# A change to a kernel

A Trainium2 kernel in raw Bass. Each change is traced through the code before it is run; then its result is given, and at the end why.

## The inputs

From the reference program:

~~~python
D_MODEL = 1024
BATCH = 1
SEQ = 256
DEPTH = 2
N_A_LAYERS = DEPTH // 2
N_B_LAYERS = DEPTH - N_A_LAYERS
HEAD_DIM = 64
N_HEADS_A = D_MODEL // HEAD_DIM
WIDTH_A = N_HEADS_A * HEAD_DIM
DECAY_LORA = 64
ICLR_LORA = 64
N_HEADS_B = D_MODEL // HEAD_DIM
WIDTH_B = N_HEADS_B * HEAD_DIM
MOBA_BLOCK = 256
MOBA_TOPK = 3
QUERY_CHUNK = 16
ROPE_THETA = 500000.0
ROPE_DIM = HEAD_DIM // 4
RMS_EPS = 1e-6
GN_EPS = 64e-5
NEG = -1e30
DEPTH_2 = 1
N_META = 16
EPS = 1e-6
BLOCK = 128
D_RNN = D_MODEL
RG_BLOCKS = 8
RG_BS = D_RNN // RG_BLOCKS
CONV_W = 4
RG_C = 8.0
MLA_HEADS = 16
Q_LORA = 384
KV_LORA = 256
QK_NOPE = 64
QK_ROPE = 32
V_DIM = 64
ROPE_BASE = 10000.0
PEER_HEADS = 8
PEER_NKEYS = 128
PEER_EXPERTS = PEER_NKEYS * PEER_NKEYS
PEER_QDIM = 256
PEER_TOPK = 16
IN_SIZES = (D_RNN, D_RNN, Q_LORA, KV_LORA, QK_ROPE, D_MODEL, D_MODEL)
IN_SPLITS = tuple(int(s) for s in np.cumsum(IN_SIZES)[:-1])
D_IN = int(sum(IN_SIZES))
_drawn_inputs = setup_inputs
def setup_inputs(seed=0):
    out = dict(first_inputs(seed))
    for name, value in second_inputs(seed + 1).items():
        if name != "x":
            out[name + "_2"] = value
    return out
def setup_inputs(seed=0):
    import zlib
    import numpy as np
    out = dict(_drawn_inputs(seed))
    spreads = {}
    factors = {'gn_w_a': 3.192,
     'gn_b_a': 3.029,
     'norm_kv': 5.745,
     'k_norm': 6.43,
     'norm_b': 5.958,
     'q_norm_b': 8.0,
     'norm1_g_2': 15.472,
     'rg_ba_2': 64.0,
     'rg_bx_2': 64.0,
     'q_norm_g_2': 34.015,
     'kv_norm_g_2': 41.901,
     'norm2_g_2': 121.979,
     'final_g_2': 183.979,
     'conv_b_2': 8.0}
    for name, (base, spread) in spreads.items():
        noise = np.random.default_rng([zlib.crc32(name.encode()), seed]).standard_normal(out[name].shape)
        drawn = base * np.exp(spread * noise) if base else spread * noise
        out[name] = jnp.asarray(drawn.astype(out[name].dtype))
    for name, factor in factors.items():
        out[name] = (out[name] * factor).astype(out[name].dtype)
    return out
~~~

## The kernel

This version passes the check below. Parts that the changes do not touch are left out, as marked.

~~~python
from contextlib import ExitStack
import numpy as np
import concourse.bass as bass
from concourse import mybir
F32 = mybir.dt.float32
U32 = mybir.dt.uint32
ALU = mybir.AluOpType
ACT = mybir.ActivationFunctionType
AX = mybir.AxisListType
P = 128
D = 1024
KT = D // P
T = 256
NM = 16
S = NM + T
TT = T // P
H = 16
HD = 64
# ... lines 19 to 23 left out
HP = 8
NK = 128
TOPK = 16
MLA_SCALE = float((64 + 32) ** -0.5)
# ... lines 28 to 31 left out
def weight_slots():
# ... lines 33 to 45 left out
    out += [(("qn", m), QT * P) for m in range(KT)]
    out += [(("qr", m), 2 * QT * P) for m in range(H // 4)]
    out += [(("gr", m), SLOT) for m in range(KT)]
    for m in range(KT):
        out += [(("rnn", m), SLOT), (("gx", m), SLOT)]
    for m in range(KT):
        out += [(("att", m), SLOT), (("ga", m), SLOT)]
    out += [(("mix", m), SLOT) for m in range(KT)]
# ... lines 54 to 62 stand in the diff
    CONST_AT[_name] = (_at, _width)
    _at += _width
CONST_N = _at
VEC_WIDTHS = [
    ("norm_a", KT), ("mu", 6 * KT), ("norm_kv", KT), ("norm_b", KT), ("k_norm", 1), ("q_norm", 1), ("norm1", KT),
    ("conv_w", 4 * KT), ("conv_b", KT), ("rg_ba", KT), ("rg_bx", KT), ("lam", KT), ("q_norm_g", QT),
    ("kv_norm_g", CT), ("norm2", KT),
]
# ... lines 71 to 75 left out
ROWS = ["kk", "ka", "rk", "gn_w", "gn_b", "final_g"]
def constants():
    c = np.zeros((P, CONST_N), np.float32)
    def put(name, a):
        at, width = CONST_AT[name]
        c[:, at:at + width] = np.asarray(a, np.float32).reshape(P, width)
    i = np.arange(P)
    put("ident", np.eye(P))
    put("ones", np.ones((P, P)))
    put("headones", (i[:, None] // HD) == (i[None, :] // HD))
# ... lines 86 to 90 left out
    put("rotate", rot)
    w, mid = -np.exp(-0.5), P // 2 - 1
    upto_mid = (i <= mid)[:, None].astype(float)
    put("cum_in", w * ((i[:, None] <= i[None, :]) - upto_mid))
    put("cum_ex", w * ((i[:, None] < i[None, :]) - upto_mid))
    put("carry", np.stack([w * (i > mid), w * (i <= mid)], 1))
# ... lines 97 to 119 left out
    put("iota", np.tile(np.arange(TOPK), (P, 1)))
# ... lines 121 to 169 left out
class Signal:
    def __init__(self, handle):
        self.handle, self.count = handle, 0
    def up(self):
        self.count += 1
        return self.handle, 1
    def dma(self):
        self.count += 16
        return self.handle, 16
class Core:
    def __init__(self, nc, ctx):
        self.nc, self.ctx = nc, ctx
        self.arena_width = 16 * 2048
# ... lines 183 to 185 left out
        self.banks = [ctx.enter_context(nc.psum_tensor(f"bank{i}", [P, 512], F32)) for i in range(8)]
# ... lines 187 to 197 left out
    def sem(self, name):
        return self.ctx.enter_context(self.nc.semaphore(name))
    def counted(self, name):
        return Signal(self.sem(name))
    def sbuf(self, name, width):
        return self.ctx.enter_context(self.nc.sbuf_tensor(name, [P, width], F32))
# ... lines 204 to 215 left out
    def filled(self, eng, key):
        b, n = self.bank_at[key]
        eng.wait_ge(self.bank_full[b].handle, n)
        return self.banks[b]
# ... lines 220 to 232 left out
        handle, one = self.weights_used.up()
        self.slot_freed[self.slot_no[key]] = (handle, self.weights_used.count)
        return handle, one
    def load_weights(self, sp, stream, upto):
        while self.slots_issued < min(upto, len(self.slots)):
            n = self.slots_issued
            if n >= RING:
                sp.wait_ge(*self.slot_freed[n - RING])
# ... lines 241 to 243 left out
            sp.dma_start(self.ring[n % RING][:, 0:width], src).then_inc(self.slot_loaded[n % RING], 16)
            self.slots_issued += 1
    def link(self, eng, name, ins):
        chain = self.chain[name]
        ins.then_inc(*chain.up())
        eng.wait_ge(chain.handle, chain.count)
# ... lines 250 to 255 left out
        at, w = CONST_AT[name]
# ... lines 257 to 260 left out
        at = VEC_AT[name][0] + n
        return g.vec[:, at:at + 1]
    return column
def time_mix(nc, core, g):
    claim, full, filled, free, copied, link = core.claim, core.full, core.filled, core.free, core.copied, core.link
    cst, vec, rows, small = cst_of(g), vec_of(g), g.rows, g.small
# ... lines 267 to 270 left out
    K, V, R, G, SIG, A, KK, tmp = (unit[6 + i] for i in range(8))
    squares = tiles(unit[13], T)
# ... lines 273 to 284 left out
    carry = small[:, 0:KT]
    key_norm, bonus, mean, inv_dev = (small[:, 32 * i:32 * i + 32] for i in range(1, 5))
# ... lines 287 to 291 left out
        at = (h % 2) * 512 + (h // 2) * HD
# ... lines 293 to 295 left out
    def sig(name):
        return core.counted("a_" + name)
# ... lines 298 to 302 left out
    with nc.Block() as block:
        @block.tensor
        def _(pe):
# ... lines 306 to 309 left out
                mm = nc.tensor.matmul(bank[:, 0:T], cst("ones"), squares[:, j, :], start=j == 0, stop=j == KT - 1)
# ... lines 311 to 331 left out
            def project(n, name):
                pe.wait_ge(mixed.handle, 2 * KT + n + 1)
                for half in range(2):
                    banks = [claim(pe, (name, t, half)) for t in range(TT)]
# ... lines 336 to 362 left out
                    mm = nc.tensor.matmul(bank[:, j:j + 1], tok(SIG, t)[:, j * P:(j + 1) * P], cst("carry", t, t + 1),
                                          start=t == 0, stop=t == 1)
            mm.then_inc(*full("carry"))
# ... lines 366 to 374 left out
                            mm = nc.tensor.transpose(bank[:, i * P:(i + 1) * P], tok(src, t)[:, j * P:(j + 1) * P], cst("ident"))
# ... lines 376 to 478 left out
                        mm = nc.tensor.transpose(bank[:, i * P:(i + 1) * P], tok(A, t)[:, j * P:(j + 1) * P], cst("ident"))
# ... lines 480 to 491 left out
        def _(act):
            for n in range(2):
                at = slice(n * KT // 2, (n + 1) * KT // 2)
                act.wait_ge(g.x_loaded[n].handle, 16)
                nc.scalar.activation(squares[:, at, :], x[:, at, :], ACT.Square).then_inc(*squared.up())
            act.wait_ge(g.eps_set.handle, 1)
            bank = filled(act, "ss_a")
            nc.scalar.activation(rstd, bank[:, 0:T], ACT.Sqrt, bias=g.eps[:, 0:1], scale=1.0 / D).then_inc(*free("ss_a"))
# ... lines 500 to 517 left out
            nc.scalar.activation(key_norm, key_norm, ACT.Sqrt).then_inc(*norms.up())
            for t in range(TT):
                for half in range(2):
# ... lines 521 to 523 left out
                    nc.scalar.activation(tok(Ei, t)[:, at], bank[:, :], ACT.Exp, scale=-1.0).then_inc(*free(("cum_in", t, half)))
            for t in range(TT):
                for half in range(2):
                    at = slice(half * 512, (half + 1) * 512)
                    bank = filled(act, ("cum_ex", t, half))
                    nc.scalar.activation(tok(Ep, t)[:, at], bank[:, :], ACT.Exp).then_inc(*free(("cum_ex", t, half)))
            bank = filled(act, "carry")
            nc.scalar.activation(carry, bank[:, 0:KT], ACT.Exp).then_inc(*free("carry"))
# ... lines 532 to 542 left out
            def square_y(t):
                act.wait_ge(centred.handle, t + 1)
                nc.scalar.activation(y_squares[t], tok(A, t), ACT.Square).then_inc(*y_squared.up())
            def deviate(t):
                act.wait_ge(variance.handle, t + 1)
                nc.scalar.activation(inv_dev[:, 16 * t:16 * t + 16], inv_dev[:, 16 * t:16 * t + 16], ACT.Sqrt,
                                     bias=g.eps[:, 1:2], scale=1.0 / HD).then_inc(*deviation.up())
            def identity(dst):
                nc.scalar.activation(dst, cst("ident").unsqueeze(1).to_broadcast([P, H, P]), ACT.Copy).then_inc(*identity_set.up())
# ... lines 552 to 590 left out
            for m in range(KT):
                copied(act, ("out_a", m))
                nc.scalar.activation(tiles(unit[15], T)[:, m, :], x[:, m, :], ACT.Square).then_inc(*g.squared_b.up())
        @block.vector
        def _(dve):
            def lk(ins):
                link(dve, "dve", ins)
# ... lines 598 to 605 left out
            for n in range(4):
                at = slice(2 * n, 2 * n + 2)
                ins = nc.vector.tensor_tensor(xx[:, at, 1:T], hn[:, at, 0:T - 1], hn[:, at, 1:T], ALU.subtract)
                if n == 0:
                    lk(ins)
                    for j in range(2):
                        nc.vector.scalar_tensor_tensor(out=mix["w"][:, j, :], in0=xx[:, j, :], scalar=vec("mu", KT + j),
                                                       in1=hn[:, j, :], op0=ALU.mult, op1=ALU.add).then_inc(*mixed.up())
# ... lines 614 to 633 left out
            nc.vector.tensor_reduce(key_norm, tiles(tmp, HD), AX.X, ALU.add).then_inc(*key_squares.up())
# ... lines 635 to 691 left out
            def finish_y(t):
# ... lines 693 to 697 left out
                nc.vector.tensor_tensor(y, y, tok(K, t), ALU.add).then_inc(*y_ready.up())
            def level(name, lev):
                return cst(name, lev * P, (lev + 1) * P).bitcast(U32).unsqueeze(1).to_broadcast([P, 4, P])
            for c in range(TT):
                if c == 1:
                    filled(dve, ("y", 0, 1))
                for grp in range(4):
                    for i in range(4):
                        key = ("ll", c, group[grp][i])
                        bank = filled(dve, key)
                        nc.vector.tensor_tensor(LL[grp][:, i, :], bank[:, :], cst("tri"), ALU.mult).then_inc(*free(key))
# ... lines 709 to 747 left out
            for m in range(KT):
                key = ("out_a", m)
                bank = filled(dve, key)
                nc.vector.tensor_tensor(x[:, m, :], x[:, m, :], bank[:, 0:T], ALU.add).then_inc(*free(key))
        @block.gpsimd
        def _(pool):
            nc.gpsimd.memset(g.eps[:, 0:1], RMS_EPS)
            nc.gpsimd.memset(g.eps[:, 1:2], GN_EPS).then_inc(*g.eps_set.up())
# ... lines 756 to 760 left out
            for n in range(2):
                pool.dma_start(rows[n], g.row(3 + n)).then_inc(*g.rows_reloaded.dma())
        @block.sync
        def _(sp):
            for n in range(2):
                at = slice(n * KT * S // 2, (n + 1) * KT * S // 2)
                sp.dma_start(g.res[:, at], g.res_in[:, at]).then_inc(*g.x_loaded[n].dma())
            first = 2 * P
            sp.dma_start(g.cst[:, 0:first], g.cst_in[:, 0:first]).then_inc(*g.ones_loaded.dma())
            sp.dma_start(g.vec, g.vec_in).then_inc(*g.vec_loaded.dma())
            core.load_weights(sp, g.stream, 1)
            sp.dma_start(lora2[0:LORA + 1, :], g.low2_in).then_inc(*g.lora_loaded.dma())
            core.load_weights(sp, g.stream, RING)
            sp.dma_start(g.cst[:, first:], g.cst_in[:, first:]).then_inc(*g.cst_loaded.dma())
            for n in range(3):
                sp.dma_start(rows[n], g.row(n)).then_inc(*g.rows_loaded.dma())
            core.load_weights(sp, g.stream, core.slot_no[("out_a", KT - 1)] + 1 + RING)
def moba(nc, core, g):
    claim, full, filled, free, copied, link = core.claim, core.full, core.filled, core.free, core.copied, core.link
    cst, vec = cst_of(g), vec_of(g)
# ... lines 781 to 783 left out
    squares, xn = tiles(unit[15], T), {"kb": tiles(unit[0], T), "qb": tiles(unit[1], T)}
# ... lines 785 to 792 left out
    def sig(name):
        return core.counted("b_" + name)
# ... lines 795 to 801 left out
    with nc.Block() as block:
        @block.tensor
        def _(pe):
# ... lines 805 to 807 left out
                mm = nc.tensor.matmul(bank[:, 0:T], cst("ones"), squares[:, j, :], start=j == 0, stop=j == KT - 1)
# ... lines 809 to 823 left out
            def head_sums(name, p):
# ... lines 825 to 827 left out
                nc.tensor.matmul(bank[:, :], cst("headones"), pair(sq[name], p), start=True, stop=True).then_inc(*full(key))
            def rotate(name, p):
# ... lines 830 to 832 left out
                nc.tensor.matmul(bank[:, :], cst("rotate"), pair(raw[name], p), start=True, stop=True).then_inc(*full(key))
# ... lines 834 to 838 left out
            for half in range(2):
                banks = [claim(pe, ("vb", t, half)) for t in range(TT)]
# ... lines 841 to 862 left out
            def scores(h):
                j, q = h // 2, HD * (h % 2)
                key = ("s_b", h)
                bank = claim(pe, key, h % 3)
                qT, kT = tiles(rotated["qb"], T)[q:q + HD, j, :], tiles(rotated["kb"], T)[q:q + HD, j, :]
                nc.tensor.matmul(bank[:, 0:P], qT[:, 0:P], kT[:, 0:P], start=True, stop=True)
                nc.tensor.matmul(bank[:, P:W3], qT[:, P:T], kT, start=True, stop=True).then_inc(*full(key))
            def turn(h):
# ... lines 871 to 874 left out
                    mm = nc.tensor.transpose(bank[:, i * P:(i + 1) * P], SC[:, h * W3 + i * P:h * W3 + (i + 1) * P], cst("ident"))
                mm.then_inc(*full(key))
            def weigh(h):
                copied(pe, ("pt_b", h))
                key = ("o_b", h // 4)
                if h % 4 == 0:
                    claim(pe, key, 6 + h // 4 % 2)
                bank = core.banks[core.bank_at[key][0]]
                pt = PT[:, h * W3:(h + 1) * W3]
                out = [bank[:, (4 * t + h % 4) * HD:(4 * t + h % 4 + 1) * HD] for t in range(2)]
                v = [V[:, t * D + h * HD:t * D + (h + 1) * HD] for t in range(2)]
                nc.tensor.matmul(out[0], pt[:, 0:P], v[0], start=True, stop=True)
                nc.tensor.matmul(out[1], pt[:, P:2 * P], v[0], start=True, stop=False)
                mm = nc.tensor.matmul(out[1], pt[:, 2 * P:W3], v[1], start=False, stop=True)
                if h % 4 == 3:
                    mm.then_inc(*full(key))
# ... lines 891 to 907 left out
                        mm = nc.tensor.transpose(bank[:, i * P:(i + 1) * P], O[:, t * D + j * P:t * D + (j + 1) * P], cst("ident"))
# ... lines 909 to 919 left out
        def _(act):
            bank = filled(act, "ss_b")
            nc.scalar.activation(rstd, bank[:, 0:T], ACT.Sqrt, bias=g.eps[:, 0:1], scale=1.0 / D).then_inc(*free("ss_b"))
            def take(name, p):
                bank = filled(act, (name, "pair", p))
                nc.scalar.activation(pair(sq[name], p), bank[:, :], ACT.Square).then_inc(*head_squares[name].up())
# ... lines 926 to 946 left out
            def exps(h):
                act.wait_ge(masked.handle, h + 1)
                for t in range(2):
                    at = slice(h * W3, h * W3 + P) if t == 0 else slice(h * W3 + P, (h + 1) * W3)
                    n = 2 * h + t
                    ins = nc.scalar.activation(SC[:, at], SC[:, at], ACT.Exp, bias=row_max[:, n:n + 1], scale=MOBA_SCALE,
                                               accum_out=den[:, n:n + 1])
# ... lines 954 to 962 left out
            for m in range(KT):
                copied(act, ("out_b", m))
                nc.scalar.activation(g.squares_c[:, m, :], tiles(g.res, S)[:, m, :], ACT.Square).then_inc(*g.squared_c.up())
        @block.vector
        def _(dve):
            def lk(ins):
                link(dve, "dve", ins)
# ... lines 970 to 976 left out
            def scale(name, p):
# ... lines 978 to 981 left out
            def turn(name, p):
# ... lines 983 to 989 left out
                dve.wait_ge(rotated_up.handle, rotated_up.count)
# ... lines 991 to 1002 left out
            def mask(h):
                bank = filled(dve, ("s_b", h))
                for t in range(2):
                    at = slice(0, P) if t == 0 else slice(P, W3)
                    width = P * (t + 1)
                    ins = nc.vector.tensor_tensor_reduce(
                        out=SC[:, h * W3 + at.start:h * W3 + at.stop], in0=bank[:, at], in1=cst("mask_b", t * T, t * T + width),
                        scale=1.0, scalar=-3e38, op0=ALU.add, op1=ALU.max, accum_out=row_max[:, 2 * h + t:2 * h + t + 1])
# ... lines 1011 to 1043 left out
            for m in range(KT):
                key = ("out_b", m)
                bank = filled(dve, key)
                nc.vector.tensor_tensor(x[:, m, :], x[:, m, :], bank[:, 0:T], ALU.add).then_inc(*free(key))
        @block.sync
        def _(sp):
            core.load_weights(sp, g.stream, core.slot_no[("out_b", KT - 1)] + 1 + RING)
def second_mix(nc, core, g):
    claim, full, filled, free, copied, link = core.claim, core.full, core.filled, core.free, core.copied, core.link
    cst, vec = cst_of(g), vec_of(g)
    taken = [0]
    def carve(width):
        taken[0] += width
        return core.arena[:, taken[0] - width:taken[0]]
    res = tiles(g.res, S)
# ... lines 1059 to 1085 left out
    def sig(name):
        return core.counted("c_" + name)
    normed, rgw_loaded, lam_exp, lam_in, decay_ready = (
        sig(n) for n in ("normed", "rgw_loaded", "lam_exp", "lam_in", "decay"))
    q_squared, kv_squared, q_normed, kv_normed = sig("q_squared"), sig("kv_squared"), sig("q_normed"), sig("kv_normed")
    padded, convolved, gated, log_decay, tanh_done, one_less, roots, rnn_ready = (
        sig(n) for n in ("padded", "convolved", "gated", "log_decay", "tanh", "one_less", "roots", "rnn"))
    kr_ready, qr_ready, masked, probs, o_ready = sig("kr"), sig("qr"), sig("masked"), sig("probs"), sig("o")
    gate_sigmoid, mixed_ready = sig("gate_sigmoid"), sig("mixed")
    with nc.Block() as block:
        @block.tensor
        def _(pe):
# ... lines 1098 to 1100 left out
                mm = nc.tensor.matmul(bank[:, 0:S], cst("ones"), g.squares_c[:, j, :], start=j == 0, stop=j == KT - 1)
# ... lines 1102 to 1125 left out
                mm = nc.tensor.matmul(bank[:, 0:T], cst("ones"), tiles(T1[:, 0:QT * T], T)[:, j, :], start=j == 0, stop=j == QT - 1)
# ... lines 1127 to 1130 left out
                mm = nc.tensor.matmul(bank[:, 0:S], cst("ones"), tiles(T2[:, 0:CT * S], S)[:, j, :], start=j == 0, stop=j == CT - 1)
# ... lines 1132 to 1170 left out
            def scores(h):
                j, q, r = h // 2, HD * (h % 2), ROPE * (h % 4)
                key = ("s_c", h)
                bank = claim(pe, key, h % 2)
                at = 0
                for t in range(TT):
                    out, keys = bank[:, at:at + KEYS[t]], KEYS[t]
                    at += keys
                    nc.tensor.matmul(out, tiles(QN, T)[q:q + HD, j, t * P:(t + 1) * P], KN[q:q + HD, j, 0:keys],
                                     start=True, stop=False)
                    mm = nc.tensor.matmul(out, tiles(QR, T)[r:r + ROPE, h // 4, t * P:(t + 1) * P], KR[r:r + ROPE, 0:keys],
                                          start=False, stop=True)
                mm.then_inc(*full(key))
            def turn(h):
# ... lines 1185 to 1189 left out
                    mm = nc.tensor.transpose(bank[:, i * P:(i + 1) * P], p[:, at:at + P], cst("ident"))
# ... lines 1191 to 1196 left out
                    mm = nc.tensor.transpose(bank[0:NM, (h % 2) * T + t * P:(h % 2) * T + (t + 1) * P], p[:, at:at + NM], cst("ident"))
                if h % 2:
                    mm.then_inc(*full(key))
            def weigh(h):
                copied(pe, ("pt_c", h))
                copied(pe, ("pm_c", h // 2))
                key = ("o_c", h // 4)
                if h % 4 == 0:
                    claim(pe, key, 6 + h // 4 % 2)
                bank = core.banks[core.bank_at[key][0]]
                pt, pm = PT[:, h * 3 * P:(h + 1) * 3 * P], PM[:, h * T:(h + 1) * T]
                out = [bank[:, (4 * t + h % 4) * HD:(4 * t + h % 4 + 1) * HD] for t in range(2)]
                v = [VT[:, t * D + h * HD:t * D + (h + 1) * HD] for t in range(2)]
                vm = VM[0:NM, h * HD:(h + 1) * HD]
                nc.tensor.matmul(out[0], pm[:, 0:P], vm, start=True, stop=False)
                nc.tensor.matmul(out[0], pt[:, 0:P], v[0], start=False, stop=True)
                nc.tensor.matmul(out[1], pm[:, P:T], vm, start=True, stop=False)
                nc.tensor.matmul(out[1], pt[:, P:2 * P], v[0], start=False, stop=False)
                mm = nc.tensor.matmul(out[1], pt[:, 2 * P:3 * P], v[1], start=False, stop=True)
                if h % 4 == 3:
                    mm.then_inc(*full(key))
# ... lines 1218 to 1222 left out
            for i in range(H + 4):
# ... lines 1224 to 1227 left out
                if i >= 4:
# ... lines 1229 to 1234 left out
                    else:
                        panel("gx", m, tokens, KT, T, first=T, bank=core.banks[2]).then_inc(*full(key))
# ... lines 1237 to 1244 left out
                        mm = nc.tensor.transpose(bank[:, i * P:(i + 1) * P], O[t][:, j * P:(j + 1) * P], cst("ident"))
# ... lines 1246 to 1258 left out
        def _(act):
            bank = filled(act, "ss_c")
            nc.scalar.activation(rstd, bank[:, 0:S], ACT.Sqrt, bias=g.eps[:, 0:1], scale=1.0 / D).then_inc(*free("ss_c"))
# ... lines 1262 to 1274 left out
            nc.scalar.activation(q_dev, bank[:, 0:T], ACT.Sqrt, bias=g.eps[:, 0:1], scale=1.0 / QL).then_inc(*free("ss_q"))
            bank = filled(act, "ss_kv")
            nc.scalar.activation(kv_dev, bank[:, 0:S], ACT.Sqrt, bias=g.eps[:, 0:1], scale=1.0 / KVL).then_inc(*free("ss_kv"))
# ... lines 1278 to 1290 left out
            nc.scalar.activation(lam_t[0], lam_t[0], ACT.Exp, scale=-1.0).then_inc(*lam_exp.up())
            for m in range(KT):
                for n, (dst, bias) in enumerate(((AA, "rg_ba"), (UU, "rg_bx"))):
                    bank = filled(act, ("rg", n, m))
                    nc.scalar.activation(tiles(dst, S)[:, m, :], bank[:, 0:S], ACT.Sigmoid, bias=vec(bias, m)).then_inc(*free(("rg", n, m)))
# ... lines 1296 to 1302 left out
            nc.scalar.activation(AA, AA, ACT.Sqrt, scale=-1.0).then_inc(*roots.up())
            for m in range(KT):
                bank = filled(act, ("gr", m))
                nc.scalar.activation(tiles(GR, T)[:, m, :], bank[:, 0:T], ACT.Gelu_apprx_tanh).then_inc(*free(("gr", m)))
            def exps(h):
                act.wait_ge(masked.handle, h + 1)
                at = h * SW
                for t in range(TT):
                    n = 2 * h + t
                    ins = nc.scalar.activation(SC[:, at:at + KEYS[t]], SC[:, at:at + KEYS[t]], ACT.Exp, bias=row_max[:, n:n + 1],
                                               scale=MLA_SCALE, accum_out=den[:, n:n + 1])
# ... lines 1314 to 1335 left out
            for m in range(KT):
                copied(act, ("mix", m))
                nc.scalar.activation(g.squares_d[:, m, :], x[:, m, :], ACT.Square).then_inc(*g.squared_d.up())
        @block.vector
        def _(dve):
            def lk(ins):
                link(dve, "dve", ins)
# ... lines 1343 to 1350 left out
            banks = [filled(dve, ("kr", m)) for m in range(2)]
            lk(nc.vector.tensor_tensor(AA[:, 0:S], banks[1][:, 0:S], cst("sin_m"), ALU.mult))
            dve.sem_inc(*free(("kr", 1)))
            nc.vector.tensor_tensor(KR, banks[0][:, 0:S], cst("cos_m"), ALU.mult).then_inc(*free(("kr", 0)))
            copied(dve, ("kr", 0))
            nc.vector.tensor_tensor(KR, KR, AA[:, 0:S], ALU.add).then_inc(*kr_ready.up())
# ... lines 1357 to 1408 left out
            nc.vector.scalar_tensor_tensor(out=AA, in0=A2, scalar=1.0, in1=T1, op0=ALU.add, op1=ALU.mult).then_inc(*one_less.up())
            dve.wait_ge(one_less.handle, 1)
            for m in range(H // 4):
                bank = filled(dve, ("qr", m))
                q, tmp = tiles(QR, T)[:, m, :], T1[:, m * T:(m + 1) * T]
                nc.vector.tensor_tensor(tmp, bank[:, T:2 * T], cst("sin_m", NM), ALU.mult)
                nc.vector.tensor_tensor(q, bank[:, 0:T], cst("cos_m", NM), ALU.mult).then_inc(*free(("qr", m)))
                copied(dve, ("qr", m))
                nc.vector.tensor_tensor(q, q, tmp, ALU.add).then_inc(*qr_ready.up())
# ... lines 1418 to 1426 left out
            def mask(h):
                bank = filled(dve, ("s_c", h))
                at = 0
                for t in range(TT):
                    ins = nc.vector.tensor_tensor_reduce(
                        out=SC[:, h * SW + at:h * SW + at + KEYS[t]], in0=bank[:, at:at + KEYS[t]],
                        in1=cst("mask_m", t * S, t * S + KEYS[t]), scale=1.0, scalar=-3e38, op0=ALU.add, op1=ALU.max,
                        accum_out=row_max[:, 2 * h + t:2 * h + t + 1])
# ... lines 1435 to 1461 left out
            for quad in range(2):
                for t in range(TT):
                    key = ("turn", "o_c", t, quad)
                    bank = filled(dve, key)
                    nc.vector.tensor_copy(OT[:, 4 * quad:4 * quad + 4, t * P:(t + 1) * P], tiles(bank[:, :], P)).then_inc(*free(key))
            for m in range(KT):
                key = ("att", m)
                at = slice(m * T, (m + 1) * T)
# ... lines 1470 to 1473 left out
                nc.vector.tensor_tensor(Y[:, at], share[m], ST[:, at], ALU.add).then_inc(*mixed_ready.up())
            for m in range(KT):
                key = ("mix", m)
                bank = filled(dve, key)
                nc.vector.tensor_tensor(x[:, m, :], x[:, m, :], bank[:, 0:T], ALU.add).then_inc(*free(key))
        @block.sync
        def _(sp):
            sp.dma_start(RGW, g.names["rg_w"]).then_inc(*rgw_loaded.dma())
            core.load_weights(sp, g.stream, core.slot_no[("mix", KT - 1)] + 1 + RING)
def experts(nc, core, g):
    claim, full, filled, free, copied, link = core.claim, core.full, core.filled, core.free, core.copied, core.link
    cst, vec = cst_of(g), vec_of(g)
    taken = [0]
    def carve(width):
        taken[0] += width
        return core.arena[:, taken[0] - width:taken[0]]
    UNITS = [(h, t) for t in range(TT) for h in range(HP)]
# ... lines 1491 to 1497 stand in the diff
    n2 = tiles(n2_flat, T)
    X2, R = carve(TT * D), carve(TT * D)
    QT_ = tiles(carve(2 * HP * T), T)
    keys = carve(2 * NK)
    score = [carve(2 * NK) for _ in range(NSC)]
    diag = [carve(P) for _ in range(ND)]
    w = [carve(TOPK * TOPK) for _ in range(5)]
    top, at_f = [carve(TOPK) for _ in range(2)], [carve(TOPK) for _ in range(2)]
    at_u, sel, digit = carve(2 * TOPK).bitcast(U32), carve(TOPK).bitcast(U32), carve(2 * TOPK)
    digit_u = carve(2 * TOPK).bitcast(U32)
    index_f, lead = carve(TOPK), carve(TOPK)
# ... lines 1509 to 1525 stand in the diff
        turn_no.append(uses[s])
# ... lines 1527 to 1539 stand in the diff
    routed, exped, weighed, dotted, activated, coef_ready = (
# ... lines 1541 to 1547 stand in the diff
        return ap[:, t * D:(t + 1) * D]
    def arrived(eng, i):
        eng.wait_ge(landed[seat[i]].handle, 16 * (turn_no[i] + 1))
    def key_half(i):
        return places[seat[i]][:, 0:D]
    def value_half(i, b):
        return places[seat[i]][:, D + b * 512:D + (b + 1) * 512]
    with nc.Block() as block:
        @block.tensor
        def _(pe):
# ... lines 1558 to 1563 left out
            for j in range(KT):
                mm = nc.tensor.matmul(bank[:, 0:T], cst("ones"), g.squares_d[:, j, :], start=j == 0, stop=j == KT - 1)
            mm.then_inc(*full("ss_d"))
            def query(m):
                key = ("wq", m)
                slot = core.weights(pe, key)
                bank = take(key)
                for k in range(KT):
                    if m == 0:
                        pe.wait_ge(normed.handle, k + 1)
                    mm = nc.tensor.matmul(bank[:, 0:T], slot[:, k * P:(k + 1) * P], n2[:, k, :], start=k == 0, stop=k == KT - 1)
                mm.then_inc(*full(key))
                core.used_by(key, key)
            def scores(n):
                h, t = UNITS[n]
                key = ("score", n)
                bank = take(key)
                for i in range(2):
                    copied(pe, ("wq", 2 * h + i))
                    mm = nc.tensor.matmul(bank[:, i * NK:(i + 1) * NK], QT_[:, 2 * h + i, t * P:(t + 1) * P],
                                          keys[:, i * NK:(i + 1) * NK], start=True, stop=True)
                mm.then_inc(*full(key))
            def turn(name, src, t):
                for quad in range(2):
                    key = ("turn", name, t, quad)
                    bank = take(key)
                    for i in range(4):
                        mm = nc.tensor.transpose(bank[:, i * P:(i + 1) * P], src[:, 4 * quad + i, t * P:(t + 1) * P], cst("ident"))
                    mm.then_inc(*full(key))
            pe.wait_ge(keys_loaded.handle, 16)
            query(0)
            query(1)
            scores(0)
            turn("n2", n2, 0)
            query(2)
            query(3)
            scores(1)
            turn("n2", n2, 1)
            query(4)
            query(5)
            scores(2)
            turn("x", x, 0)
            turn("x", x, 1)
            later = EARLY
            for n, (h, t) in enumerate(UNITS):
# ... lines 1609 to 1616 stand in the diff
                        first, last = h == 0 and k == 0, h == HP - 1 and k == TOPK - 1
                        for b in range(2):
# ... lines 1619 to 1629 stand in the diff
            nc.scalar.activation(rstd, bank[:, 0:T], ACT.Sqrt, bias=g.eps[:, 0:1], scale=1.0 / D).then_inc(*free("ss_d"))
            def query(m):
                bank = filled(act, ("wq", m))
                nc.scalar.activation(QT_[:, m, :], bank[:, 0:T], ACT.Copy).then_inc(*free(("wq", m)))
            def scores(n):
                bank = filled(act, ("score", n))
                if n >= NSC:
                    act.wait_ge(routed.handle, n - NSC + 1)
                nc.scalar.activation(score[n % NSC], bank[:, 0:2 * NK], ACT.Copy).then_inc(*free(("score", n)))
            def turn(name, dst, t):
                for quad in range(2):
                    key = ("turn", name, t, quad)
                    bank = filled(act, key)
                    nc.scalar.activation(dst[:, t * D + quad * 512:t * D + (quad + 1) * 512], bank[:, :], ACT.Copy)\
                      .then_inc(*free(key))
            def exps(n):
# ... lines 1646 to 1656 stand in the diff
            scores(0)
            turn("n2", X2, 0)
            query(2)
            query(3)
            scores(1)
            turn("n2", X2, 1)
            query(4)
            query(5)
            scores(2)
            turn("x", R, 0)
# ... lines 1667 to 1696 stand in the diff
            def lk(ins):
                link(dve, "dve", ins)
            copied(dve, "ss_d")
            lk(nc.vector.reciprocal(rstd, rstd))
            for j in range(KT):
                ins = nc.vector.scalar_tensor_tensor(out=n2[:, j, :], in0=x[:, j, :], scalar=vec("norm2", j), in1=rstd,
                                                     op0=ALU.mult, op1=ALU.mult)
                ins.then_inc(*normed.up())
            def by_row(ap):
                return ap.unsqueeze(2).to_broadcast([P, TOPK, TOPK])
            def by_column(ap):
                return ap.unsqueeze(1).to_broadcast([P, TOPK, TOPK])
# ... lines 1709 to 1717 left out
            def route(n):
                copied(dve, ("score", n))
                for i in range(2):
                    yield from top16(score[n % NSC][:, i * NK:(i + 1) * NK], w[i][:, 0:NK], top[i],
                                     at_u[:, i * TOPK:(i + 1) * TOPK])
                    lk(nc.vector.tensor_copy(at_f[i], at_u[:, i * TOPK:(i + 1) * TOPK]))
                    yield
                lk(nc.vector.tensor_tensor(tiles(w[2], TOPK), by_row(top[0]), by_column(top[1]), ALU.add))
                yield
                yield from top16(w[2], w[3], unit(chosen, n), sel)
                nc.vector.tensor_scalar(digit_u[:, 0:TOPK], sel, 4, None, ALU.logical_shift_right)
                lk(nc.vector.tensor_scalar(digit_u[:, TOPK:2 * TOPK], sel, 15, None, ALU.bitwise_and))
                lk(nc.vector.tensor_copy(digit, digit_u))
                nc.vector.tensor_scalar(neg_max[:, n:n + 1], unit(chosen, n)[:, 0:1], -1.0, None, ALU.mult)
                yield
                for i in range(2):
                    lk(nc.vector.tensor_tensor(tiles(w[i], TOPK), by_row(digit[:, i * TOPK:(i + 1) * TOPK]),
                                               by_column(cst("iota")), ALU.is_equal))
                    yield
                    lk(nc.vector.tensor_tensor(tiles(w[i], TOPK), tiles(w[i], TOPK), by_column(at_f[i]), ALU.mult))
                    yield
                    lk(nc.vector.tensor_reduce(lead if i == 0 else index_f, tiles(w[i], TOPK), AX.X, ALU.add))
                    yield
                nc.vector.scalar_tensor_tensor(out=unit(index, n), in0=lead, scalar=float(NK), in1=index_f, op0=ALU.mult,
                                               op1=ALU.add).then_inc(*routed.up())
                dve.wait_ge(routed.handle, n + 1)
            def weigh(n):
                dve.wait_ge(exped.handle, n + 1)
                lk(nc.vector.reciprocal(total[:, n:n + 1], total[:, n:n + 1]))
# ... lines 1747 to 1801 stand in the diff
            for i in range(N * TOPK):
                if i % TOPK == 0:
# ... lines 1804 to 1809 stand in the diff
                    pool.wait_ge(used.handle, before[i] + 1)
                pool.indirect_dma_start(out=places[seat[i]], out_offset=None, in_=g.names["peer"],
                                        in_offset=bass.IndirectOffsetOnAxis(ap=index[:, i:i + 1], axis=0))\
                    .then_inc(*landed[seat[i]].dma())
        @block.sync
        def _(sp):
            sp.dma_start(keys, g.names["keys"]).then_inc(*keys_loaded.dma())
# ... lines 1817 to 1825 stand in the diff
    with ExitStack() as ctx:
        core = Core(nc, ctx)
        g = Globals()
        g.res = core.sbuf("res", KT * S)[:, :]
        g.cst = core.sbuf("cst", CONST_N)[:, :]
        g.vec = core.sbuf("vec", VEC_N)[:, :]
        rows = core.sbuf("row", 3 * D)
        g.rows = [rows[:, n * D:(n + 1) * D] for n in range(3)]
        g.row_pair = rows[:, 0:2 * D]
        g.small = core.sbuf("small", 256)[:, :]
        g.wide = core.sbuf("wide", 1024)[:, :]
        g.eps = core.sbuf("eps", 4)[:, :]
        g.lora2 = core.arena[:, 12 * 2048:13 * 2048]
        g.res_in, g.cst_in, g.vec_in, g.low2_in = names["res"], names["cst"], names["vec"], names["low2"]
# ... lines 1840 to 1842 left out
        g.row = lambda n: names["rows"][n:n + 1, :].to_broadcast([P, D])
# ... lines 1844 to 1851 left out
def kernel(**inputs):
# ... lines 1853 to 1855 left out
    res = np.concatenate([w["meta_tokens_2"], w["x"][0]], 0).T
# ... lines 1857 to 1881 left out
~~~

## The check

Each version is built for the chip and then run in the instruction-level simulator with its race detector on. The run must end, and the outputs must be finite and agree with the reference within bounds. A version can fail by a data race, a semaphore race, a deadlock, NaN or inf, wrong values, a read of memory that it has not written, or a refusal by the build. The simulator fills memory that was never written with NaN and refuses most reads of bytes that still belong to an earlier tile.

## Change 1, to the kernel above

~~~diff
--- before.py
+++ after.py
@@ -54,9 +54,9 @@
     out += [(("wq", m), SLOT) for m in range(2 * HP)]
     return out
 CONST_WIDTHS = [
-    ("ident", P), ("ones", P), ("headones", P), ("rotate", P), ("cum_in", P), ("cum_ex", P), ("carry", 2),
+    ("ident", P), ("ones", P), ("iota", TOPK), ("headones", P), ("rotate", P), ("cum_in", P), ("cum_ex", P), ("carry", 2),
     ("tri", 4 * P), ("level", 7 * P), ("level_t", 7 * P), ("cos_b", T), ("sin_b", T), ("mask_b", 2 * T),
-    ("cos_m", S), ("sin_m", S), ("mask_m", 2 * S), ("iota", TOPK),
+    ("cos_m", S), ("sin_m", S), ("mask_m", 2 * S),
 ]
 CONST_AT, _at = {}, 0
 for _name, _width in CONST_WIDTHS:
@@ -1491,7 +1491,7 @@
     N = len(UNITS)
     ND, NSC, ROW = 8, 3, 2 * D
     EARLY = 6
-    LATER = 64
+    TURNED, LATER = 12, 72
     x = tiles(g.res, S)[:, :, NM:]
     squares = carve(KT * T)
     n2_flat = carve(KT * T)
@@ -1509,17 +1509,21 @@
     chosen = carve(N * TOPK)
     index = carve(N * TOPK).bitcast(U32)
     weight, dots, act_out = (carve(N * TOPK) for _ in range(3))
-    neg_max, total, dev = carve(N), carve(N), carve(2)
+    neg_max, total, dev = carve(N), carve(N), carve(2 * TT + 1)
     rstd = g.wide[:, 0:T]
     final_g = g.rows[2]
-    free_now = [squares, g.row_pair] + [carve(ROW) for _ in range((core.arena_width - taken[0]) // ROW)]
+    spent = CONST_AT["headones"][0]
+    free_now = [squares, g.row_pair] + [g.cst[:, spent + n * ROW:spent + (n + 1) * ROW] for n in range(2)] + [carve(ROW) for _ in range((core.arena_width - taken[0]) // ROW)]
     free_later = [n2_flat] + [core.ring_flat[:, n * ROW:(n + 1) * ROW] for n in range(RING * SLOT // ROW)]
-    places = free_now + free_later
+    free_turned = [g.res[:, 0:ROW]]
+    places = free_now + free_turned + free_later
     seat, turn_no, before = [], [], []
     order, uses, latest = list(range(len(free_now))), [0] * len(places), [None] * len(places)
     for i in range(N * TOPK):
+        if i == TURNED:
+            order = [len(free_now)] + order
         if i == LATER:
-            order = list(range(len(free_now), len(places))) + order
+            order = list(range(len(free_now) + 1, len(places))) + order
         s = order.pop(0)
         order.append(s)
         seat.append(s)
@@ -1527,13 +1531,10 @@
         before.append(latest[s])
         uses[s] += 1
         latest[s] = i
-    GROUPS = [[range(4 * q, 4 * q + 4) for q in range(4)] for _ in range(N)]
-    GROUPS[N - 1] = [range(0, 4), range(4, 8), range(8, 12), range(12, 14), range(14, 15), range(15, 16)]
-    group_no, count = {}, 0
-    for n in range(N):
-        for q in range(len(GROUPS[n])):
-            count += 1
-            group_no[n, q] = count
+    PAIRS = TOPK // 2
+    def asks(n, q):
+        m = n * PAIRS + q
+        return m % 3 == 2 and EARLY + m // 3 < 2 * HP
     def sig(name):
         return core.counted("d_" + name)
     normed, keys_loaded, row_loaded = sig("normed"), sig("keys_loaded"), sig("row_loaded")
@@ -1541,7 +1542,8 @@
         sig(n) for n in ("routed", "exp", "weighed", "dotted", "activated", "coef"))
     used, diag_ready = sig("used"), sig("diag")
     landed = [sig(f"landed{n}") for n in range(len(places))]
-    summed, final_sq, final_dev, out_ready, stored = sig("summed"), sig("final_sq"), sig("final_dev"), sig("out"), sig("stored")
+    summed, final_sq, mean_sq, final_dev, out_ready, stored = (
+        sig(n) for n in ("summed", "final_sq", "mean_sq", "final_dev", "out", "stored"))
     def unit(ap, n):
         return ap[:, n * TOPK:(n + 1) * TOPK]
     def half(ap, t):
@@ -1609,8 +1611,8 @@
                 if h == 0:
                     for b in range(2):
                         claim(pe, ("sum", t, b), 2 * t + b)
-                for q, picks in enumerate(GROUPS[n]):
-                    for k in picks:
+                for q in range(PAIRS):
+                    for k in (2 * q, 2 * q + 1):
                         i = n * TOPK + k
                         arrived(pe, i)
                         pe.wait_ge(diag_ready.handle, i + 1)
@@ -1619,11 +1621,11 @@
                             mm = nc.tensor.matmul(core.banks[2 * t + b][:, :], diag[i % ND], value_half(i, b),
                                                   start=first, stop=last)
                         mm.then_inc(*used.up())
-                    if later < 2 * HP:
+                    if asks(n, q):
                         query(later)
                         later += 1
-                    if q == 2 and n + 3 < N:
-                        scores(n + 3)
+                if n + 3 < N:
+                    scores(n + 3)
         @block.scalar
         def _(act):
             bank = filled(act, "ss_d")
@@ -1646,11 +1648,14 @@
                 act.wait_ge(routed.handle, n + 1)
                 nc.scalar.activation(unit(weight, n), unit(chosen, n), ACT.Exp, bias=neg_max[:, n:n + 1],
                                      accum_out=total[:, n:n + 1]).then_inc(*exped.up())
+            def square(t, b):
+                act.wait_ge(summed.handle, 2 * t + b + 1)
+                at = slice(b * 512, (b + 1) * 512)
+                nc.scalar.activation(half(X2, t)[:, at], half(R, t)[:, at], ACT.Square, accum_out=dev[:, 2 * t + b:2 * t + b + 1])\
+                  .then_inc(*final_sq.up())
             def deviate(t):
-                act.wait_ge(summed.handle, t + 1)
-                nc.scalar.activation(half(X2, t), half(R, t), ACT.Square, accum_out=dev[:, t:t + 1]).then_inc(*final_sq.up())
-                act.wait_ge(final_sq.handle, t + 1)
-                nc.scalar.activation(dev[:, t:t + 1], dev[:, t:t + 1], ACT.Sqrt, bias=g.eps[:, 0:1], scale=1.0 / D)\
+                act.wait_ge(mean_sq.handle, t + 1)
+                nc.scalar.activation(dev[:, 2 * t:2 * t + 1], dev[:, 2 * t:2 * t + 1], ACT.Sqrt, bias=g.eps[:, 0:1], scale=1.0 / D)\
                   .then_inc(*final_dev.up())
             query(0)
             query(1)
@@ -1667,30 +1672,33 @@
             turn("x", R, 1)
             exps(0)
             exps(1)
-            later, issued = EARLY, EARLY
+            later, asked = EARLY, False
             for n, (h, t) in enumerate(UNITS):
-                for q, picks in enumerate(GROUPS[n]):
-                    at = slice(n * TOPK + picks[0], n * TOPK + picks[-1] + 1)
-                    act.wait_ge(dotted.handle, n * TOPK + picks[-1] + 1)
-                    nc.scalar.activation(act_out[:, at], dots[:, at], ACT.Gelu_apprx_tanh).then_inc(*activated.up())
-                    if later < issued:
-                        query(later)
-                        later += 1
-                    if q == 3 and n + 3 < N:
-                        scores(n + 3)
-                    act.wait_ge(coef_ready.handle, group_no[n, q])
-                    for k in picks:
-                        i = n * TOPK + k
+                for q in range(PAIRS):
+                    i = n * TOPK + 2 * q
+                    act.wait_ge(dotted.handle, i + 2)
+                    nc.scalar.activation(act_out[:, i:i + 2], dots[:, i:i + 2], ACT.Gelu_apprx_tanh).then_inc(*activated.up())
+                    act.wait_ge(coef_ready.handle, n * PAIRS + q + 1)
+                    for i in (i, i + 1):
                         if i >= ND:
                             act.wait_ge(used.handle, i - ND + 1)
                         nc.scalar.activation(diag[i % ND], cst("ident"), ACT.Copy, scale=act_out[:, i:i + 1])\
                           .then_inc(*diag_ready.up())
-                    if issued < 2 * HP:
-                        issued += 1
-                    if n == HP and q == 2:
+                    if asked:
+                        query(later)
+                        later += 1
+                    asked = asks(n, q)
+                    if q == 0 and 2 < n + 2 < N:
+                        scores(n + 2)
+                    if n == HP and q in (2, 3):
+                        square(0, q - 2)
+                    if n == HP and q == 4:
                         deviate(0)
                 if n + 2 < N:
                     exps(n + 2)
+            nc.scalar.activation(dev[:, 2 * TT:2 * TT + 1], g.eps[:, 0:1], ACT.Sqrt)
+            square(1, 0)
+            square(1, 1)
             deviate(1)
         @block.vector
         def _(dve):
@@ -1747,55 +1755,59 @@
                 nc.vector.tensor_scalar(unit(weight, n), unit(weight, n), total[:, n:n + 1], None, ALU.mult).then_inc(*weighed.up())
                 dve.wait_ge(weighed.handle, n + 1)
             def coefficients(n, q):
-                at = slice(n * TOPK + GROUPS[n][q][0], n * TOPK + GROUPS[n][q][-1] + 1)
-                dve.wait_ge(activated.handle, group_no[n, q])
-                nc.vector.tensor_tensor(act_out[:, at], act_out[:, at], weight[:, at], ALU.mult).then_inc(*coef_ready.up())
+                i = n * TOPK + 2 * q
+                dve.wait_ge(activated.handle, n * PAIRS + q + 1)
+                nc.vector.tensor_tensor(act_out[:, i:i + 2], act_out[:, i:i + 2], weight[:, i:i + 2], ALU.mult)\
+                  .then_inc(*coef_ready.up())
             def add_up(t):
                 dve.wait_ge(used.handle, (t + 1) * HP * TOPK)
                 copied(dve, ("turn", "x", t, 1))
                 for b in range(2):
                     at = half(R, t)[:, b * 512:(b + 1) * 512]
-                    ins = nc.vector.tensor_tensor(at, at, core.banks[2 * t + b][:, :], ALU.add)
-                ins.then_inc(*summed.up())
+                    nc.vector.tensor_tensor(at, at, core.banks[2 * t + b][:, :], ALU.add).then_inc(*summed.up())
+            def mean(t):
+                dve.wait_ge(final_sq.handle, 2 * t + 2)
+                nc.vector.tensor_tensor(dev[:, 2 * t:2 * t + 1], dev[:, 2 * t:2 * t + 1], dev[:, 2 * t + 1:2 * t + 2], ALU.add)\
+                  .then_inc(*mean_sq.up())
             def scale_out(t):
+                d = dev[:, 2 * t:2 * t + 1]
                 dve.wait_ge(final_dev.handle, t + 1)
                 dve.wait_ge(row_loaded.handle, 16)
-                lk(nc.vector.reciprocal(dev[:, t:t + 1], dev[:, t:t + 1]))
-                nc.vector.scalar_tensor_tensor(out=half(R, t), in0=half(R, t), scalar=dev[:, t:t + 1], in1=final_g, op0=ALU.mult,
-                                               op1=ALU.mult).then_inc(*out_ready.up())
+                dve.wait_ge(summed.handle, 2 * t + 2)
+                lk(nc.vector.reciprocal(d, d))
+                for b in range(2):
+                    at = slice(b * 512, (b + 1) * 512)
+                    nc.vector.scalar_tensor_tensor(out=half(R, t)[:, at], in0=half(R, t)[:, at], scalar=d, in1=final_g[:, at],
+                                                   op0=ALU.mult, op1=ALU.mult).then_inc(*out_ready.up())
             for n in range(2):
                 for _ in route(n):
                     pass
-            behind = None
             for n, (h, t) in enumerate(UNITS):
                 routing = route(n + 2) if n + 2 < N else iter(())
                 if h == 0:
                     copied(dve, ("turn", "n2", t, 1))
-                for q, picks in enumerate(GROUPS[n]):
-                    for k in picks:
-                        i = n * TOPK + k
+                for q in range(PAIRS):
+                    for i in (n * TOPK + 2 * q, n * TOPK + 2 * q + 1):
                         arrived(dve, i)
                         row = key_half(i)
                         ins = nc.vector.tensor_tensor_reduce(out=row, in0=row, in1=half(X2, t), scale=1.0, scalar=0.0, op0=ALU.mult,
                                                              op1=ALU.add, accum_out=dots[:, i:i + 1])
                         ins.then_inc(*dotted.up())
-                        for _ in range(2):
-                            next(routing, None)
-                        if q == 0 and k == 0:
-                            weigh(n)
-                        if k == min(picks[0] + 1, picks[-1]) and behind is not None:
-                            coefficients(*behind)
-                            behind = None
-                    behind = (n, q)
+                    if q == 0:
+                        weigh(n)
+                    for _ in range(3):
+                        next(routing, None)
+                    coefficients(n, q)
                     if n == HP and q == 1:
                         add_up(0)
                     if n == HP and q == 3:
+                        mean(0)
+                    if n == HP and q == 5:
                         scale_out(0)
                 for _ in routing:
                     pass
-                if n == N - 1:
-                    coefficients(*behind)
             add_up(1)
+            mean(1)
             scale_out(1)
         @block.gpsimd
         def _(pool):
@@ -1804,6 +1816,8 @@
                     pool.wait_ge(routed.handle, i // TOPK + 1)
                 if i == 0:
                     pool.wait_ge(g.rows_reloaded.handle, 32)
+                if i == TURNED:
+                    filled(pool, ("turn", "x", TT - 1, 1))
                 if i == LATER:
                     filled(pool, ("wq", 2 * HP - 1))
                 if before[i] is not None:
@@ -1817,9 +1831,11 @@
             sp.dma_start(final_g, g.row(5)).then_inc(*row_loaded.dma())
             core.load_weights(sp, g.stream, len(core.slots))
             for t in range(TT):
-                sp.wait_ge(out_ready.handle, t + 1)
-                sp.dma_start(g.out[t * P:(t + 1) * P, :], half(R, t)).then_inc(*stored.dma())
-            sp.wait_ge(stored.handle, 16 * TT)
+                for b in range(2):
+                    at = slice(b * 512, (b + 1) * 512)
+                    sp.wait_ge(out_ready.handle, 2 * t + b + 1)
+                    sp.dma_start(g.out[t * P:(t + 1) * P, at], half(R, t)[:, at]).then_inc(*stored.dma())
+            sp.wait_ge(stored.handle, 32 * TT)
 class Globals:
     pass
 def build(nc, names, out, stages=9):
~~~

### Trace

1. The hunks, in order:
- `CONST_WIDTHS`: `iota` moves to column 256.
- Places: `TURNED, LATER = 12, 72`; `dev` grows to 5 columns; two places are cut from `g.cst` and one from `g.res`; `order` gets a new insert.
- `GROUPS` becomes `PAIRS = 8`, with `asks(n, q)`.
- New semaphore `mean_sq`; `landed` gains entries.
- PE: picks go in pairs, queries follow `asks`, and `scores(n + 3)` comes after the unit.
- ACT: `square`/`deviate`, per-pair gelu and diag, delayed `query`, `scores(n + 2)` at `q == 0`, and a Sqrt warm-up into `dev[:, 4]`.
- DVE: per-pair coefficients with no lag, three `next(routing)` per pair, and `mean`.
- Pool: a wait at `TURNED`.
- SP: stores by half row.

2. Constants. `ident` is at 0, `ones` at 128, `iota` at 256 to 272, `headones` at 272. The first load still covers columns 0 to 256, which are `ident` and `ones`; `iota` comes with the second load. The two `g.cst` places are columns 272 to 2320 and 2320 to 4368. The rows from `headones` on sum to 512+2+512+896+896+256+256+512+272+272+544 = 4930, so the table ends at 5202 and the places fit. The printed lines of `experts` use only `ident`, `ones` and `iota`, all below 272. Closed.

3. Arena. The printed carves come to 17141 columns with the 5-column `dev`: 12288 for the five big buffers (`squares`, `n2_flat`, `X2`, `R`, `QT_`), 3328 for keys, score, diag and w, 208 small, 1280 for the per-unit arrays, 37 for the rest. Of 32768 columns, 15627 remain, giving 7 places. `free_now` has 2+2+7 = 11 members, `free_turned` is index 11, and `free_later` starts at 12. This matches `order = [len(free_now)] + order` and `range(len(free_now) + 1, ...)`.

4. Does gathered row 12 overwrite `x` too soon? Row 11 reuses seat 0 and row 12 takes seat 11, `g.res[:, 0:2048]`. Pool first runs `filled(pool, ("turn", "x", TT - 1, 1))`, the last transpose that reads `x`. PE reached it after `normed` 8 in `query(0)`, so the DVE reads of `x` are finished too. The wait touches a semaphore only, so GpSimd does not touch PSUM. Closed by that line.

5. `LATER`. `asks` is true for m = 2, 5, ..., 29, ten queries, 6 to 15. The last is n=3, q=5, after rows 58 and 59. Pool waits for `("wq", 15)` before row 72, with rows up to 71 already issued, so the wait does not depend on itself. It covers the ring and `n2_flat`.

6. Query supply on PE. Unit 0 issues 6 and 7; `scores(3)` follows and needs both copied. ACT does `query(6)` at q=3 and `query(7)` at q=6, one pair after the ask. Unit 1 asks at q=0, 3, 6 for 8, 9, 10; `scores(4)` needs 8 and 9. Unit 2 asks at q=1, 4, 7 for 11, 12, 13; `scores(5)` needs 10 and 11. ACT takes 13 at unit 3, q=0, before `scores(5)`, in the order PE issued them. Closed.

7. The score copy against the routing that reads it. ACT issues `scores(n + 2)` inside unit n at `q == 0`, under `2 < n + 2 < N`. Scores 0 to 2 are copied before the loop; score 3 is copied in unit 1. DVE in unit n has `routing = route(n + 2)`, whose first statement is `copied(dve, ("score", n))` with argument n+2. Is that copy always reachable without DVE?

8. Unit 0. DVE runs dots 0 and 1, `weigh(0)`, then `next(routing)` on `route(2)`. Its wait is for score 2, copied by ACT before the loop. `coefficients(0, 0)` follows, then q=1 to 7. `coef_ready` ends at 8, and the routing is drained so `routed` is 3. ACT finishes its unit 0 with `exps(2)`. PE runs its unit 0 and issues `scores(3)` into a bank.

9. Unit 1, q=0, DVE order: dots 16 and 17 (`dotted` reaches 18); `weigh(1)`, which needs `exped` 2, already given by `exps(1)`; then `for _ in range(3): next(routing, None)`. The first `next` enters `route(3)` and waits for score 3 to be released. Only after it comes `coefficients(1, 0)`, the increment that takes `coef_ready` to 9.

10. Unit 1, q=0, ACT order: `act.wait_ge(dotted.handle, 18)` passes; the gelu raises `activated` to 9; then `act.wait_ge(coef_ready.handle, n * PAIRS + q + 1)` is a wait for 9. After that come the two diag writes, `asked` (false, since m=7 is no ask), and only then `scores(3)`, whose `.then_inc(*free(("score", n)))` is the sole release of score 3.

11. Can either wait be met otherwise? `coef_ready` rises only in `coefficients`, eight times in unit 0, so 9 needs unit 1. The release of `("score", 3)` comes only from ACT's `scores(3)`. The body of `copied` is left out, but its other uses (`copied(dve, "ss_d")` after ACT's `free("ss_d")`) show a wait on the reader's release. The Trainium skill's architecture page says each engine has its own instruction stream and engines synchronize only through semaphores, so neither queue can step past its blocked wait. DVE waits for ACT and ACT waits for DVE. The removed code copied `scores(n + 3)` at q=3 of the unit before, so this cycle came with the move.

12. Remaining places. Unit 1's diag 16 and 17 are never written, so PE stops at `diag_ready` 17 and Pool stops when its places run out. The tail is not reached: `square(0, q)` waits on `summed`, `mean` adds two columns after `final_sq` 2t+2, and the stores count 32 per t, four of 16, 64 in all. These counts agree.

13. Weighing. The place reuse in `g.cst` and `g.res` closes in steps 2 and 4. The cycle of steps 9 to 11 holds on every schedule, with no dependence on timing, and is met at the second unit, before any output is stored. The new semaphore total cannot be formed from the printed lines. The forecast is a hang in `experts`, with DVE on the score 3 release and ACT on `coef_ready` 9.

Verdict before the run: it deadlocks (chance of passing: 3 in 100).

### Result

The version deadlocked.

~~~text
DeadlockException: Deadlock detected!
simulate(): machine quiescent with 17 timeline(s) still parked — deadlock:
  Core 0: ACT waits for DVE, DVE waits for ACT.
  Core 0: ACT is stuck at I-7212 (EventSemaphore, just before kernel.py:1685): d_coef (Sem199) is 8 and must be >= 9. DVE I-8390 (TensorTensor, kernel.py:1760) would add 1, but comes 5 instructions after I-8382, where DVE is stuck; 119 more instructions would add to it.
  Core 0: DVE is stuck at I-8382 (Max, kernel.py:1718): bank5_free (Sem113) is 61 and must be >= 62. ACT I-7218 (Activation, kernel.py:1640) would add 1, but comes 4 instructions after I-7212, where ACT is stuck; 5 more instructions would add to it.
  Core 0: PL is stuck at I-10004 (RegisterMove, just before kernel.py:1825): d_used (Sem200) is 16 and must be >= 17. PE I-6014 (Matmult, kernel.py:1621) would add 1, but comes 1 instruction after I-6013, where PE is stuck;
~~~

## Trying a fix

Steps 9 to 11 found this: ACT lacks `d_coef` 9 (I-7212), DVE lacks `bank5_free` 62, score 3's release (I-8382). The cut PL line is downstream. Copying the score before ACT's coefficient wait breaks the cycle and keeps DVE's routing between dots and coefficients.

~~~diff
--- before.py
+++ after.py
@@ -1679,4 +1679,6 @@
                     act.wait_ge(dotted.handle, i + 2)
                     nc.scalar.activation(act_out[:, i:i + 2], dots[:, i:i + 2], ACT.Gelu_apprx_tanh).then_inc(*activated.up())
+                    if q == 0 and 2 < n + 2 < N:
+                        scores(n + 2)
                     act.wait_ge(coef_ready.handle, n * PAIRS + q + 1)
                     for i in (i, i + 1):
@@ -1689,6 +1691,4 @@
                         later += 1
                     asked = asks(n, q)
-                    if q == 0 and 2 < n + 2 < N:
-                        scores(n + 2)
                     if n == HP and q in (2, 3):
                         square(0, q - 2)
~~~

PE issues score 3 after unit 0, whose diagonals and queries 6 and 7 ACT has already supplied, so ACT can copy it without `coef_ready` 9. In unit 3 score 5 is now copied before query 13; that is safe if the left-out `take` gives them different banks, which is likely. The tail's `summed`, `final_sq` and `mean_sq` waits follow their producers. A race in the new places or the unreached tail is the remaining risk. Chance of passing: 87 in 100.

The patched version passed the check.

The run confirms that the cycle is gone and that the unreached tail and new places pass the check; the patched version was not run on a chip. The patch cures the fault. It keeps routing between the dots and the coefficients, and gives up only having score `n + 2` copied after the first diag writes and, in unit 3, after query 13. The forecast's word on `take` guessed at left-out lines; the pass shows no stop over banks.

## Why change 1 failed

Each engine follows its own instruction stream, and engines meet only through semaphores, says the Trainium skill's architecture page, so a release must not sit behind a wait whose increment needs it. Copying `scores(n + 3)` at `q == 3` of the preceding unit protected these lines before. A chip would hang too: the skill's debugging page lists unsatisfiable semaphore waits as a cause of hangs.

The trace in hindsight. The trace's forecast was right; steps 9 to 11 decided it and hold. Recounted and confirmed: 17141 arena columns, 7 spare places, 5202 constant columns, ten queries ending at unit 3, q=5, and 64 for the stores.

Step 12's side stops agree too: row 28 reuses the seat of row 16, which explains where Pool stopped. Step 11 inferred the left-out body of `copied` from other uses; the message bears it out. Step 13 left the semaphore total open; the build ran.

Step 6's order, query 13 before score 5 on ACT, is reversed in the patched version, which passed. The place reuse of steps 2 and 4 stays in it, which settles that reuse for the simulator only.

To carry over. When a copy or release moves behind a wait on another engine, run both queues for the first trip that uses it, and check that the other engine does not need that release, directly or through a third engine, before the increment being waited for.
